# A change to a kernel

A Trainium2 kernel in Tile. Each change is traced through the code before it is run; then its result is given, and at the end why.

## The inputs

From the reference program:

~~~python
D_MODEL = 1024
BATCH = 1
SEQ = 1024
DEPTH = 1
NSA_HEADS = 8
NSA_KV_HEADS = 2
NSA_HEAD_DIM = 64
NSA_GROUP = NSA_HEADS // NSA_KV_HEADS
NSA_WIDTH = NSA_HEADS * NSA_HEAD_DIM
CMP_BLOCK = 32
CMP_STRIDE = 16
SLC_BLOCK = 64
SLC_TOPK = 16
WINDOW = 512
Q_BLOCK = 128
FORCE_SCORE = 1e4
NEG_INF = -1e30
RWKV_HEADS = 8
RWKV_HEAD_DIM = 64
RWKV_WIDTH = RWKV_HEADS * RWKV_HEAD_DIM
DECAY_RANK = 64
ICLR_RANK = 64
VRES_RANK = 32
GATE_RANK = 128
LNX_EPS = 1e-5 * RWKV_HEAD_DIM
D_FF = 2816
CONV_WIDTH = 3
EPS = 1e-6
NSA_Q_COLS = NSA_WIDTH
NSA_KV_COLS = NSA_KV_HEADS * NSA_HEAD_DIM
NSA_GATE_COLS = NSA_HEADS * 3
RWKV_SPLITS = (RWKV_WIDTH, RWKV_WIDTH, RWKV_WIDTH, DECAY_RANK, ICLR_RANK, GATE_RANK)
RWKV_COLS = sum(RWKV_SPLITS)
MERGE_COLS = 2 * D_MODEL
IN_SPLITS = (NSA_Q_COLS, NSA_KV_COLS, NSA_KV_COLS, NSA_KV_COLS, NSA_KV_COLS, NSA_KV_COLS, NSA_KV_COLS, NSA_GATE_COLS, RWKV_COLS, MERGE_COLS)
IN_COLS = sum(IN_SPLITS)
kernel_name = 'nsa_rwkv7_gated_hybrid'
~~~

The reference program's inputs, by name, type and shape:

~~~text
x: float32 [1, 1024, 1024]
norm_mix: float32 [1, 1024]
norm_ffn: float32 [1, 1024]
w_in: float32 [1, 1024, 5144]
qk_gain: float32 [1, 4, 64]
cmp_pe: float32 [1, 2, 32, 64]
cmp_w1: float32 [1, 2, 32, 64, 64]
cmp_w2: float32 [1, 2, 64, 64]
rwkv_mu: float32 [1, 1792]
rwkv_w0: float32 [1, 512]
rwkv_w_up: float32 [1, 64, 512]
rwkv_a0: float32 [1, 512]
rwkv_a_up: float32 [1, 64, 512]
rwkv_g_up: float32 [1, 128, 512]
rwkv_k_k: float32 [1, 512]
rwkv_k_a: float32 [1, 512]
rwkv_r_k: float32 [1, 8, 64]
rwkv_ln_w: float32 [1, 512]
rwkv_ln_b: float32 [1, 512]
vres_v0: float32 [0, 512]
vres_v1: float32 [0, 512, 32]
vres_v2: float32 [0, 32, 512]
proj_nsa: float32 [1, 512, 1024]
proj_rwkv: float32 [1, 512, 1024]
w_out: float32 [1, 1024, 1024]
ffn_up: float32 [1, 1024, 5632]
ffn_conv: float32 [1, 3, 5632]
ffn_down: float32 [1, 2816, 1024]
~~~

## The kernel

This version passes the check below. Parts that the changes do not touch are left out, as marked.

~~~python
from contextlib import ExitStack
import numpy as np
import concourse.bass as bass
import concourse.tile as tile
from concourse import mybir
F32 = mybir.dt.float32
FR = mybir.dt.float32r
F16 = mybir.dt.float16
BF = mybir.dt.bfloat16
AF = mybir.ActivationFunctionType
ALU = mybir.AluOpType
AX = mybir.AxisListType
PSUM = bass.MemoryType.PSUM
DRAM = bass.MemoryType.DRAM
S = 1024
EPS = 1e-6
LNX_EPS = 1e-5 * 64
NEG = -1e30
RATE1 = 1.0
RSH = 22000
RL = (3, 4)
LOL = (0, 0, 0, 0)
HF = 1
T0 = 0
FT0 = ("PP", "MM")
RATE2 = 0.15
NB2, NB4 = 4, 2
SP1 = 3
LB = dict(zk=2, lw=2)
KB = dict(AR=3, GRB=3, X=2, UV=3, BK=2, GA=2, bonus=3)
SOLV = 1
ENG = dict(kk="V", kh="G", ka="G", e1="G", t1="V", c3="V", b1="V", b0="V", yc="V", uv="V", wt="A", tz="G", w1="A", w2="A")
WTAG = "B"
FST = None
RBANK = {"P": [0, 1]}
PF1, PF2, UW, BOFF = 10000, 10000, 300, 500
SOLP = ()
LAG = 1
NMF = 8
PHM = 3
PHA = ()
NZS = 3
KY = (0, 1, 0, 0, 0)
OTAG = "A"
RTAG = "M"
VPA = 3
VPB = 1
VAT = (0, 0, 1)
PKT = "MM"
QPOS = (1, 1)
MARK = (3, 1, 2, 0)
NPOOL = ()
YE = 3
DPS = (12, 6, 6, 6, 6, 9, 12, 12, 12)
DI = 40
KT = 5
GAPS = (1, 1, 3)
SVP = 20000
SVI = 1
NE = 6
WV = (3, 99, 1)
WK = (0, 200)
LV = 20
NEW = 4
TSTEPS = [(0, 0), (0, 1), (1, 1), (2, 2), (2, 3), (3, 3)]
PFD = 3
DSEQ = "nnsnsnsn"
GD = 6
GT = 7
GE = 6
GV = 0
HL = 2
FO = (12, 13, "L", 0, "L", 8, "L", 4, "L")
LY = (3,)
KL = 2
NK = (4, 5, 6, 7, 0, 1, 2, 3)
XT = ("hhi_6", "hlo_5", "hlo_6", "hlo_7")
HT = ("hhi_4", "hlo_4", "hhi_5", "hhi_0", "hhi_7", "hlo_0", "hhi_1", "hlo_1", "hhi_2", "hlo_2", "hhi_3", "hlo_3", "hhi_6",
      "hlo_5", "hlo_6", "hlo_7")
CW = -0.5 * float(np.exp(-0.5))
LN2 = 0.6931471805599453
PAR = {}
_n = 0
for _k, _c in (("norm_mix", 8), ("norm_ffn", 8), ("gain", 4), ("mu", 14), ("w0", 4), ("a0", 4), ("k_k", 4),
               ("k_a", 4), ("r_k", 4), ("ln_w", 4), ("ln_b", 4), ("conv", 132), ("sel", 3)):
    PAR[_k] = (_n, _c)
    _n += _c
NPAR = _n
CST = {}
_n = 0
for _k, _c in (("ident", 128), ("blk", 128), ("mdT", 128), ("meT", 128), ("md", 128), ("me", 128),
               ("mcT", 1024), ("mc", 512), ("gm", 128), ("i64", 64)):
    CST[_k] = (_n, _c)
    _n += _c
NCST = _n
NMB = CST["gm"][0]
def _cols(a):
    return np.ascontiguousarray(a.reshape(-1, 128).T)
def layout(inp):
    f = np.float32
    d = {}
# ... lines 102 to 139 left out
    d["cw2"] = np.ascontiguousarray(inp["cmp_w2"][0])
    p = ar(128)
    blk = (p[:, None] // 64 == p[None, :] // 64).astype(f)
    key, tok = p[:, None], p[None, :]
    mdT = np.where(key > tok, NEG, 0.0)
    meT = np.where(key <= tok, NEG, 0.0)
    n64 = ar(64)
    mcT = np.where(16 * p[:, None] + 31 > ar(S)[None, :], NEG, 0.0)
    mc = mcT[:64].T.reshape(8, 128, 64).transpose(1, 0, 2).reshape(128, 512)
    s64, t64 = p[:, None] % 64, n64[None, :]
    gm = np.concatenate([s64 < t64, s64 <= t64], 1)
    i64 = s64 == t64
    c = {"gm": gm, "i64": i64, "ident": np.eye(128), "blk": blk, "mdT": mdT, "meT": meT, "md": mdT.T, "me": meT.T, "mcT": mcT, "mc": mc}
    d["cst"] = np.ascontiguousarray(np.concatenate([c[k] for k in CST], 1).astype(f))
    return d
def build(tc, D, dbg=None, upto=99):
    nc = tc.nc
    V, A, G, T = nc.vector, nc.scalar, nc.gpsimd, nc.tensor
    dbg = dbg or {}
    def load(t, src):
        return nc.sync.dma_start(t, src)
    with ExitStack() as ctx:
        def pool(name, bufs=1, space=None, stack=ctx, **kw):
            if space is not None:
                kw["space"] = space
            return stack.enter_context(tc.tile_pool(name=name, bufs=bufs, **kw))
        cp = pool("cst")
        pp = pool("ps", 1, PSUM)
        wp = pool("w")
        dr = pool("dram", 1, DRAM)
        cst_f = cp.tile([128, 256], F32, name="cst_f")
        load(cst_f, D["cst"][:, 0:256])
        ident, blk = cst_f[:, 0:128], cst_f[:, 128:256]
        par = cp.tile([128, NPAR], F32, name="par")
        load(par, D["par"])
        def P(name, j=0):
            o = PAR[name][0]
            return par[:, o + j:o + j + 1]
        ones = cp.tile([128, 128], F32, name="ones")
        G.memset(ones, 1.0)
        lnw = cp.tile([128, 1], F32, name="lnw")
        A.preload_act_table_set("natural_log_exp_and_others")
        A.activation(lnw, ones[:, 0:1], AF.Ln)
# ... lines 183 to 192 stand in the diff
            b.append(b.pop(0))
            return pp.tile([128, 512], F32, name="ps" + tag, tag=f"bank{b[-1]}", bufs=1)
        def ktiles(p, name):
            return [p.tile([128, 512], FR, name=f"{name}_{k}", tag=f"{name}_{k}") for k in range(8)]
        hst = [ExitStack(), ExitStack()]
        hhi, hlo = [None, None], [None, None]
        for h in (1, 0):
            hp = pool(f"h{h}", 1, stack=hst[h])
            hhi[h], hlo[h] = ktiles(hp, "hhi"), ktiles(hp, "hlo")
            if h == 1:
                FP = {"h": hp, "f": pool("fill", 1, stack=hst[1])}
            else:
                pst = ExitStack()
                prep = pool("pre", 1, stack=pst, side="right")
        H = [slice(0, 512), slice(512, 1024)]
        def rstd_of(h, pss, rstd):
            A.activation(rstd[:, H[h]], pss, AF.Ln, bias=epst[:, 0:1], scale=1.0 / 1024)
            A.activation(rstd[:, H[h]], rstd[:, H[h]], AF.Exp, scale=-0.5)
        def ks_(t, k):
            return t[k] if isinstance(t, list) else t[:, k]
        def normed(h, xs, gname, rstd, hi, lo, tmp):
            for k in range(8):
                hf = tmp.tile([128, 512], F32, name="hf", bufs=3)
                V.scalar_tensor_tensor(hf, xs[k][:, H[h]], P(gname, k), rstd[:, H[h]], op0=ALU.mult, op1=ALU.mult)
                A.activation(ks_(hi[h], k), hf, AF.Copy)
                (G if k in NPOOL else V).tensor_sub(ks_(lo[h], k), hf, ks_(hi[h], k).bitcast(F32))
        lastw = [None]
        wk = [0]
        def wload(src, nk, pool_=None):
            t_ = pool_ or wp
            n = nk if pool_ else 8
            hi = t_.tile([128, n, 128], FR, name="whi", bufs=2)
            lo = t_.tile([128, n, 128], FR, name="wlo", bufs=2)
            raw = t_.tile([128, n, 128], F32, name="wraw", bufs=2)[:, :nk]
            lastw[0] = load(raw, src).ins
            A.activation(hi[:, :nk], raw, AF.Copy)
            wk[0] += 1
            (V if WK[0] <= wk[0] < WK[1] else G).tensor_sub(lo[:, :nk], raw, hi[:, :nk].bitcast(F32))
            return hi, lo
        lastm = [None]
        def mm3(ps, whi, wlo, xhi, xlo, nk, first=0):
            n = 0
# ... lines 235 to 240 left out
        def mm3s(prods, xhi, xlo, nk, lol=0, ko=None, kl=0):
            for k in range(nk if lol else 0):
                for ps_, w_ in prods:
                    for a in (0, 1):
                        T.matmul(ps_, w_[a][:, k], ks_(xhi, k), start=(k == 0 and a == 0), stop=False)
                        yield
            for k in range(nk if lol else 0):
                for ps_, w_ in prods:
                    T.matmul(ps_, w_[0][:, k], ks_(xlo, k), start=False, stop=(k == nk - 1))
# ... lines 250 to 252 left out
            for ps2, kk in [(prods, ks[:cut_])] + [([p_], ks[cut_:]) for p_ in prods]:
                for k in kk:
                    for a, b in ((0, xhi), (0, xlo), (1, xhi)):
                        for ps_, w_ in ps2:
                            T.matmul(ps_, w_[a][:, k], ks_(b, k), start=(k == ks[0] and a == 0 and b is xhi),
                                     stop=(k == ks[-1] and a == 1))
                            yield
        def run(g):
            if g is not None:
                for _ in g:
                    pass
        def passes(src, xhi, xlo, nk, evac, halves=(0, 1), tag="P"):
            hi, lo = src if isinstance(src, tuple) else wload(src, nk)
            for h in halves:
                pj = ps(tag)
                yield from mm3(pj, hi, lo, xhi[h], xlo[h], nk)
                evac(h, pj)
        def project(*a, **kw):
            run(passes(*a, **kw))
        onsa_d = dr.tile([4, 128, S], F32, name="onsa_d")
        orw_d = [dr.tile([4, 128, 512], F32, name=f"orw_d{h}") for h in range(2)]
        sg_d = dr.tile([16, 128, S], F32, name="sg_d")
        z_d = dr.tile([14, 128, S], F32, name="z_d")
        lw_d = dr.tile([4, 128, S], F32, name="lw_d")
        al_d = dr.tile([4, 128, S], F32, name="al_d")
        ar_d = dr.tile([8, 128, 2, 512], F32, name="ar_d")
        bk_d = dr.tile([8, 128, 4, 4, 64], F32, name="bk_d")
        ad_d = dr.tile([128, 8, 256], F32, name="ad_d")
        rk_d = dr.tile([4, 128, S], F32, name="rk_d")
        np_d = [dr.tile([8, 128, 512], F32, name=f"np_d{h}") for h in range(2)]
        x2_d = [dr.tile([8, 128, 512], F32, name=f"x2_d{h}") for h in range(2)]
        th_d = [dr.tile([22, 128, 512], F32, name=f"th_d{h}") for h in range(2)]
        cvl = cp.tile([128, NE, 2, 2], F32, name="cvl")
        km_d = dr.tile([4, 128, S], F32, name="km_d")
        gt_d = dr.tile([4, 128, S], F32, name="gt_d")
        pd = cp.tile([128, 30], F32, name="pd")
        o = PAR["mu"][0]
        V.tensor_scalar(pd[:, 0:14], par[:, o:o + 14], -1.0, 1.0, op0=ALU.mult, op1=ALU.add)
        o = PAR["w0"][0]
        V.tensor_scalar(pd[:, 14:22], par[:, o:o + 8], 0.5, None, op0=ALU.mult)
        o = PAR["k_a"][0]
        V.tensor_scalar(pd[:, 22:26], par[:, o:o + 4], 0.5, None, op0=ALU.mult)
# ... lines 295 to 301 stand in the diff
        Vs = ap_.tile([128, 8, 2, 130], F16, name="Vs")
        Vw = ap_.tile([128, 8, 2, 130], F16, name="Vw")
        Vc = ap_.tile([128, 1, 2, 130], F16, name="Vc")
        G.memset(Vs[:, :, :, 64:65], 1.0)
        G.memset(Vw[:, :, :, 64:65], 1.0)
        G.memset(Vc, 0.0)
        G.memset(Vc[:, :, :, 64:65], 1.0)
        gat = ap_.tile([128, 8, 24], F32, name="gat")
        with ExitStack() as st:
            xp = pool("x", 1, stack=st)
            W01 = []
            xs = [xp.tile([128, S], F32, name=f"x{k}") for k in range(8)]
            for h in range(2):
                for k in range(8):
                    load(xs[k][:, H[h]], D["xT"][k][:, H[h]])
                W01.append(wload(D["w_t"][h], 8))
            rstd = xp.tile([128, S], F32, name="rstd")
            for h in range(2):
                pss = ps("M")
                for k in range(8):
                    sq = xp.tile([128, 512], F32, name="sq", bufs=3)
                    A.activation(sq, xs[k][:, H[h]], AF.Square)
                    T.matmul(pss, ones, sq, start=(k == 0), stop=(k == 7))
                rstd_of(h, pss, rstd)
                normed(h, xs, "norm_mix", rstd, hhi, hlo, xp)
        kr = [0]
        def ktile(x):
            kr[0] += x == "s"
            t_ = {"s": ("t1", "cum"), "r": ("e2", "BK"), "n": ("km", "kk")}[x][kr[0] % 2]
            return prep.tile([128, 512], F32, name="k" + x, tag=t_, bufs=1)
        def qtile(x):
            return AQ["p"].tile([128, 512], F32, name="q" + x, tag={"s": "nsq", "n": "nsq", "r": "nrs"}[x], bufs=2)
        def rms64(px, n, gcol, out, mk):
            sq = mk("s")
            A.activation(sq[:, :n], px, AF.Square)
            pss = ps(RTAG)
            T.matmul(pss[:, :n], blk, sq[:, :n], start=True, stop=True)
            rs = mk("r")
            A.activation(rs[:, :n], pss[:, :n], AF.Ln, bias=epst[:, 0:1], scale=1.0 / 64)
            A.activation(rs[:, :n], rs[:, :n], AF.Exp, scale=-0.5)
            V.scalar_tensor_tensor(out, px, gcol, rs[:, :n], op0=ALU.mult, op1=ALU.mult)
        WT = D["w_t"]
        kst1, kst2 = {}, {}
        for nm, n in (("s", S), ("w", S), ("c", 128)):
            for g in range(2):
                kst1[nm, g] = ap_.tile([128, n], F16, name=f"k1{nm}{g}")
                kst2[nm, g] = ap_.tile([128, n], F16, name=f"k2{nm}{g}")
        def kstack(nm, br, kh, kl):
            n = kh.shape[1]
            so = PAR["sel"][0] + br
            for g in range(2):
                own = slice(64 * g, 64 * g + 64)
                oth = slice(64 - 64 * g, 128 - 64 * g)
                nc.sync.dma_start(kst1[nm, g][own], kh[own])
                nc.sync.dma_start(kst1[nm, g][oth], kl[own])
                nc.sync.dma_start(kst2[nm, g][own], kh[own])
                V.tensor_copy(kst2[nm, g][oth], par[oth, so:so + 1].to_broadcast([64, n]))
        AQ, pms = {}, []
        def kphase():
            tmp = AQ["k"]
            cl4 = [prep.tile([128, 512], F32, name=f"cl{i}", tag=t_) for i, t_ in enumerate(("km", "kk", "t1", "cum"))]
            n_ = NMB - 256
# ... lines 364 to 370 stand in the diff
                   for kv, tg_ in enumerate((("zk", "lw"), ("zr", "al")))]
            cw2 = tmp.tile([128, 2, 128], F32, name="cw2")
            pe = tmp.tile([128, 2, 16], F32, name="pe")
            load(pe, D["pe"])
            G.memset(cw2, 0.0)
            for g in range(2):
                for kv in range(2):
                    load(cw2[64 * g:64 * g + 64, kv, 64 * g:64 * g + 64], D["cw2"][kv])
            for kv in range(2):
                for j in range(2):
                    load(cw1[kv][j], D["cw1"][kv][:, 8 * j:8 * j + 8])
            kcn = tmp.tile([128, 128], F32, name="kcn")
            G.memset(kcn, 0.0)
            hids = []
            for kv in range(2):
                for g in range(2):
                    for j in range(2):
                        G.tensor_copy(zp[g][:, :, 65 * j:65 * j + 1], pe[:, kv, 8 * j:8 * j + 8][:, :, None])
                def ev(h, pj):
                    for g in range(2):
                        for r in range(2):
                            dst = zp[g][64 * r:64 * r + 64, :, 1 + 32 * h:33 + 32 * h]
                            src = pj[64 * g:64 * g + 64].rearrange("p (n l r) -> p l n r", l=8, r=2)[:, :, :, r]
                            if r == g:
                                A.activation(dst, src, AF.Copy)
                            else:
                                V.tensor_copy(dst, src)
                project(W01[kv], hhi, hlo, 8, ev, tag="PB"[kv])
                yield KY[kv]
                ph = ps("A")
                for l in range(16):
                    j, c = divmod(l, 8)
                    for g in range(2):
                        T.matmul(ph[64 * g:64 * g + 64, j:j + 64], cw1[kv][j][:, c], zp[g][:, c, 2 * j:2 * j + 64],
                                 start=(l == 0), stop=(l == 15), skip_group_check=True)
                cb_ = tmp.tile([128, 1], F32, name="cvb", bufs=2)
                A.activation(cb_, ph[:, 0:1], AF.Copy)
                V.tensor_add(cb_, cb_, ph[:, 64:65])
                hid = tmp.tile([128, 63], F32, name="hid", bufs=2)
                V.tensor_scalar(hid, ph[:, 1:64], cb_, None, op0=ALU.add)
                th = tmp.tile([128, 63], F32, name="th")
                A.activation(th, hid, AF.Exp, scale=-1.0)
                V.tensor_scalar(th, th, 1.0, None, op0=ALU.add)
                V.reciprocal(th, th)
                V.tensor_mul(hid, th, hid)
                hids.append(hid)
            for kv, hid in enumerate(hids):
                if kv == 0:
# ... lines 419 to 421 left out
                    kch = tmp.tile([128, 128], F16, name="kch")
                    kcl = tmp.tile([128, 128], F16, name="kcl")
# ... lines 424 to 432 left out
            for nm, br, wi, gi in (("s", 0, 2, 2), ("w", 1, 3, 3)):
                if br:
                    qproj(0, "A", ktile)
                kh = tmp.tile([128, S], F16, name="kh")
                kl = tmp.tile([128, S], F16, name="kl")
# ... lines 438 to 442 left out
                project(WT[wi], hhi, hlo, 8, ev, tag="PB"[br])
                kstack(nm, br, kh, kl)
                yield KY[2 + br]
        def vnat():
# ... lines 447 to 467 left out
            V.tensor_scalar(gat, gat, 1.0, None, op0=ALU.add)
# ... lines 469 to 471 left out
        def qproj(i, tag="P", mk=None):
            mk = mk or qtile
            qh = AQ["q"].tile([128, S], F16, name="qh", bufs=2)
            ql = AQ["q"].tile([128, S], F16, name="ql", bufs=2)
            def ev(h, pj):
                qn = mk("n")
                rms64(pj, 512, P("gain", 0), qn, mk)
# ... lines 479 to 481 left out
                V.tensor_sub(ql[:, H[h]], qn, qh[:, H[h]])
            project(WT[4 + i], hhi, hlo, 8, ev, tag=tag)
            qpair[i] = (qh, ql)
        def attention():
            AQ["q"] = pool("attq", 1, stack=ast, side="right")
            for i in range(2):
                m = AQ["q"].tile([128, 8, 128], F16, name=f"Mt{i}")
                G.memset(m, 0.0)
                Mt.append(m)
            kst = ExitStack()
            AQ["k"] = pool("ktmp", 1, stack=kst, side="right")
            yield from kphase()
            yield KY[4]
            for i in range(4):
                qh, ql = qpair.pop(i)
                for g in range(2):
                    head = 4 * g + i
                    own = slice(64 * g, 64 * g + 64)
                    oth = slice(64 - 64 * g, 128 - 64 * g)
                    qd = AQ["q"].tile([128, S], F16, name="qd", bufs=3)
                    q2 = AQ["q"].tile([128, S], F16, name="q2", bufs=3)
                    nc.sync.dma_start(qd[own], qh[own])
                    nc.sync.dma_start(qd[oth], qh[own])
                    nc.sync.dma_start(q2[own], ql[own])
                    if (g, 0) == QPOS and i < 3:
                        qproj(i + 1)
                    mp = AQ["q"].tile([128, 2, 3, 8], F32, name="mp", bufs=2)
                    G.memset(mp[:, 1], -3.0e38)
                    for br, nm in ((0, "s"), (1, "w")):
                        for t in range(8):
                            lo_ = 0 if br == 0 else max(0, t - 4)
                            nb = t + 1 - lo_
                            tk = slice(t * 128, t * 128 + 128)
                            for x, b0 in enumerate(range(0, nb, 4)):
                                b1 = min(nb, b0 + 4)
                                extra = []
                                if b1 == nb:
                                    extra.append((nb - 1, "md"))
                                if br == 1 and t >= 4 and b0 == 0:
                                    extra.append((0, "me"))
                                pm = ps("M")
                                pmi = T.matmul(pm[:, 0:(b1 - b0) * 128], qd[:, tk],
                                         kst1[nm, g][:, (lo_ + b0) * 128:(lo_ + b1) * 128],
# ... lines 525 to 531 stand in the diff
                            vnat()
                            kst.close()
                            AQ["p"] = pool("attp", 1, stack=ast, side="right")
                        yield 0.4
                    if (g, 1) == QPOS and i < 3:
                        qproj(i + 1)
                    pm = ps("M")
# ... lines 539 to 545 stand in the diff
                    V.tensor_scalar(mx, mx, -4.0e6, -1.0 / 64, op0=ALU.max, op1=ALU.mult)
                    M = Mt[(2 * i + g) % 2]
                    mo = oth.start
                    V.tensor_copy(M[:, :, mo:mo + 3], mx.rearrange("p b t -> p t b"))
                    V.tensor_sub(M[:, :, mo + 3:mo + 6], mx.rearrange("p b t -> p t b"), M[:, :, mo:mo + 3])
                    for h in range(2):
                        pm = ps("M")
                        for t in range(4):
                            T.matmul(pm[:, t * 128:t * 128 + 128], M[:, 4 * h + t], identh, start=(t == 0),
                                     stop=(t == 3), skip_group_check=True)
                        A.activation(q2[oth, H[h]], pm[oth], AF.Copy)
                    if g == 0:
                        onat = AQ["p"].tile([128, 8, 128], F32, name="onat", bufs=2)
                    for br, nm in ((0, "s"), (1, "w"), (2, "c")):
                        vt = (Vs, Vw, Vc)[br]
                        nkey = 128
                        for h in range(2):
                            po = ps("B")
                            pov = po[:, 0:260].rearrange("p (t c) -> p t c", c=65)
                            first = True
                            kbs = range(1) if br == 2 else range(0 if br == 0 else max(0, 4 * h - 4), 4 * h + 4)
                            for kb in kbs:
                                t0 = 4 * h if br == 2 else max(kb, 4 * h)
                                t1 = 4 * h + 4 if br != 1 else min(kb + 5, 4 * h + 4)
                                ks = slice(kb * 128, kb * 128 + nkey)
                                b0 = 4 * h
                                rg = slice((t0 - b0) * 128, (t1 - b0) * 128)
                                tg = slice(t0 * 128, t1 * 128)
                                extra = []
                                if br == 2:
                                    extra.append((rg, C("mcT")[:, tg]))
                                else:
                                    if t0 == kb:
                                        extra.append((slice((kb - b0) * 128, (kb - b0 + 1) * 128), C("mdT")))
                                    if br == 1 and t1 == kb + 5:
                                        extra.append((slice((kb + 4 - b0) * 128, (kb + 5 - b0) * 128), C("meT")))
                                pa = ps("A")
                                ins = T.matmul(pa[0:nkey, rg], kst1[nm, g][:, ks], qd[:, tg], start=True, stop=False)
# ... lines 584 to 590 stand in the diff
                                pl = AQ["p"].tile([128, 512], F16, name="pl", bufs=3)
                                A.activation(ph[0:nkey, rg], pa[0:nkey, rg], AF.Exp, scale=0.125)
                                A.activation(pf[0:nkey, rg], pa[0:nkey, rg], AF.Exp, scale=0.125)
                                V.tensor_sub(pl[0:nkey, rg], pf[0:nkey, rg], ph[0:nkey, rg])
                                for t in range(t0 - b0, t1 - b0):
                                    tk = slice(t * 128, t * 128 + 128)
                                    T.matmul(pov[:, t, :], ph[0:nkey, tk], vt[0:nkey, kb, g, 0:65],
                                             start=first, stop=False, skip_group_check=True)
                                    first = False
                                    T.matmul(pov[:, t, 0:64], ph[0:nkey, tk], vt[0:nkey, kb, g, 65:129],
                                             start=False, stop=False, skip_group_check=True)
                                    T.matmul(pov[:, t, :], pl[0:nkey, tk], vt[0:nkey, kb, g, 0:65],
                                             start=False, stop=True, skip_group_check=True)
                            cf = AQ["p"].tile([128, 4], F32, name="cf", bufs=3)
                            gi = (head * 3) + (1, 2, 0)[br]
                            V.scalar_tensor_tensor(cf, pov[:, :, 64], 1e-30, gat[:, 4 * h:4 * h + 4, gi],
                                                   op0=ALU.max, op1=ALU.mult)
                            V.reciprocal(cf, cf)
                            dst = onat[:, 4 * h:4 * h + 4, 64 * g:64 * g + 64]
                            cbr = cf[:, :, None].to_broadcast([128, 4, 64])
                            if br == 0:
                                V.tensor_tensor(dst, pov[:, :, 0:64], cbr, op=ALU.mult)
                            else:
                                ot = AQ["p"].tile([128, 4, 64], F32, name="ot", bufs=2)
                                V.tensor_tensor(ot, pov[:, :, 0:64], cbr, op=ALU.mult)
                                G.tensor_add(dst, dst, ot)
                            yield (0.6, 0.6, 0.15)[br]
                for h in range(2):
                    pt = ps(OTAG)
                    for t in range(4):
                        T.transpose(pt[:, t * 128:t * 128 + 128], onat[:, 4 * h + t], ident)
                    oT = AQ["p"].tile([128, 512], F32, name="oT", bufs=1)
                    A.activation(oT, pt, AF.Copy)
                    nc.sync.dma_start(onsa_d[i][:, H[h]], oT)
                    if "oT" in dbg:
                        nc.sync.dma_start(dbg["oT"][i][:, H[h]], oT)
        def zproj(gi):
            last = FP["f"].tile([128, 1], F32, name="zlast", bufs=2)
            def ev(h, pj):
                z = FP["f"].tile([128, 512], F32, name="zs", bufs=NZS)
                A.activation(z, pj, AF.Copy, scale=pd[:, gi:gi + 1])
                V.scalar_tensor_tensor(z[:, 1:512], pj[:, 0:511], P("mu", gi), z[:, 1:512],
                                       op0=ALU.mult, op1=ALU.add)
                if h == 0:
                    A.activation(last, pj[:, 511:512], AF.Copy)
                else:
                    V.scalar_tensor_tensor(z[:, 0:1], last, P("mu", gi), z[:, 0:1], op0=ALU.mult, op1=ALU.add)
                nc.sync.dma_start(z_d[gi][:, H[h]], z)
            yield from passes(WT[8 + gi], hhi, hlo, 8, ev)
# ... lines 640 to 645 left out
        kb_ = cp.tile([128, 1], F32, name="kbias")
        G.memset(kb_, 15.0 * LN2)
        rmask = prep.tile([128, 8, 64], BF, name="rmask")
        G.memset(rmask, 1.0)
        G.memset(rmask[:, :, 0:1], 0.0)
        sc_all = cp.tile([128, 8, 3, 4], F32, name="sc_all")
# ... lines 652 to 664 left out
        def nproj(*ms):
# ... lines 666 to 674 left out
            for h in range(2):
# ... lines 676 to 678 left out
                for m in ms:
                    V.scalar_tensor_tensor(sg[m, h], sg[m, h], 1.0, pj[m], op0=ALU.add, op1=ALU.mult)
# ... lines 681 to 697 left out
        def gated(ms, h, hi, lo, s1, yt, pool_=None):
            ws, pj = [], []
            for m, s_ in zip(ms, s1):
                ws.append(wload(D["p_rwkv"][m], 4, pool_))
# ... lines 702 to 704 left out
                pj.append(ps("PB"[h]))
            with tc.issue_after(ob["wl"]) if h and ms[0] >= GD else ExitStack():
                yield from mm3s(list(zip(pj, ws)), hi, lo, 4, LOL[1]) if len(ms) > 1 else mm3(pj[0], *ws[0], hi, lo, 4)
            for p_, s_, y_ in zip(pj, s1, yt):
                with tc.issue_after(ob["nl"]) if h and ms[0] >= GE else ExitStack():
                    V.scalar_tensor_tensor(s_, s_, 1.0, p_, op0=ALU.add, op1=ALU.mult)
# ... lines 711 to 713 left out
        def ysplit(m):
# ... lines 715 to 720 left out
            ob.setdefault("yh", []).append(hi)
            ob.setdefault("yl", []).append(lo)
# ... lines 723 to 732 left out
        def wout0(m):
# ... lines 734 to 738 left out
            V.scalar_tensor_tensor(xr, pj, 0.5, xr, op0=ALU.mult, op1=ALU.add)
            nc.sync.dma_start(x2_d[0][m], xr)
            ob.setdefault("xr", []).append(xr)
# ... lines 742 to 750 left out
        def norm0():
# ... lines 752 to 761 left out
            for n, k in enumerate(NK):
# ... lines 763 to 772 left out
                los.append(V.tensor_sub(lo[k], t, hi[k].bitcast(F32)).ins)
# ... lines 774 to 776 left out
        def ffn0(i, tags="PP", gate=None, evac=None):
            uv, us, ws, pjs = [], [], [], []
            for o in range(2):
                us.append(FP["f"].tile([128, 512], F32, name="fu", bufs=3))
                ws.append(wload(D["f_up"][22 * o + i], 8))
                pjs.append(ps(tags[o]))
# ... lines 783 to 793 left out
            V.scalar_tensor_tensor(th, th, 1.0, uv[0], op0=ALU.add, op1=ALU.mult)
            V.scalar_tensor_tensor(th, th, 0.5, uv[1], op0=ALU.mult, op1=ALU.mult)
            nc.sync.dma_start(th_d[0][i], th)
        def evict(i, o, pj, u, evac):
            ci = 22 * o + i
            with tc.issue_after(evac) if evac is not None else ExitStack():
                A.activation(u, pj, AF.Copy, scale=P("conv", 88 + ci))
                A.activation(cvl[:, i, o], pj[:, 510:512], AF.Copy)
                for d in (1, 2):
                    V.scalar_tensor_tensor(u[:, d:512], pj[:, 0:512 - d], P("conv", 44 * (2 - d) + ci), u[:, d:512],
                                           op0=ALU.mult, op1=ALU.add)
# ... lines 805 to 814 left out
        def prelude(j, h):
# ... lines 816 to 822 left out
            kk, t1, cum, e2 = (tl(n_) for n_ in ("kk", "t1", "cum", "e2"))
            G.tensor_scalar(kk, zk, P("k_k", j), 0.0, op0=ALU.mult, op1=ALU.add)
            A.activation(t1, kk, AF.Square)
            V.tensor_tensor_scan(cum, rmask.rearrange("p c s -> p (c s)"), lw, 0.0, op0=ALU.mult, op1=ALU.add)
# ... lines 827 to 842 left out
            E("t1").tensor_mul(zr, zr, km)
            nc.sync.dma_start(rk_d[j][:, H[h]], zr)
            BK = prep.tile([128, 4, 4, 64], F32, name="BK", bufs=1)
# ... lines 846 to 848 left out
            T.matmul(pk, blk, t1, start=True, stop=True)
            V.tensor_scalar(t1, pk, 1e-24, None, op0=ALU.max)
            A.activation(t1, t1, AF.Ln, scale=float(2.0 ** 30))
            A.activation(t1, t1, AF.Exp, scale=-0.5, bias=kb_)
            E("kk").tensor_mul(kk, kk, t1)
# ... lines 854 to 856 left out
            E("b0").tensor_tensor(BK[:, :, 0:4:3, :], c2(al), c2(cum), op=ALU.mult)
# ... lines 858 to 875 left out
        def loraproj():
# ... lines 877 to 884 left out
            whi = [pt("lhi0", "t1"), pt("lhi1", "cum"), FP["f"].tile([128, 512], FR, name="lhi2", tag="yx")]
# ... lines 886 to 893 left out
            for h in range(2):
# ... lines 895 to 900 left out
                for q in range(3):
                    x = xs_[q]
                    t = FP["f"].tile([128, 512], F32, name="lx", tag="fu", bufs=3)
                    if q == 2:
                        load(t, z_d[13][:, H[h]])
                        A.activation(t, t, AF.Tanh, scale=0.5)
                        V.tensor_scalar(t, t, 0.5, 0.5, op0=ALU.mult, op1=ALU.add)
# ... lines 908 to 918 left out
                for j in range(4):
                    jc = slice(j * 128, j * 128 + 128)
                    for q in range(3):
# ... lines 922 to 932 left out
                        else:
# ... lines 934 to 936 left out
                            if q == 1:
                                t2 = FP["f"].tile([128, 512], F32, name="zs", bufs=NZS)
                                G.tensor_scalar(t2, t, pd[:, 22 + j:23 + j], pd[:, 26 + j:27 + j], op0=ALU.mult,
                                                op1=ALU.add)
                                nc.sync.dma_start(km_d[j][:, H[h]], t2)
                            G.tensor_scalar(t, t, c_, c_, op0=ALU.mult, op1=ALU.add)
# ... lines 943 to 1005 left out
        banks["C"] = banks["B"]
# ... lines 1007 to 1018 left out
        for j in range(4):
            G.tensor_scalar(blkr[:, j], blk, P("r_k", j), 0.0, op0=ALU.mult, op1=ALU.add)
# ... lines 1021 to 1035 left out
        def tr4(tag, fn):
            pt = ps(tag)
            for p in range(4):
                T.transpose(pt[:, p * 128:p * 128 + 128], fn(p), ident)
            return pt
        loaded = {}
        def prefetch(n):
            AR = nm("AR", (128, 2, 512), KB["AR"])
            BK = nm("BK", (128, 4, 4, 64), KB["BK"])
            t1, zv = nm("t1"), nm("zv")
# ... lines 1046 to 1048 left out
            load(j4(t1), jts(rk_d, n))
            loaded[n] = AR, BK, t1, zv
        solved = {}
        def solve(k):
# ... lines 1053 to 1062 left out
            for s_ in range(31):
                w_, r_ = 31 - s_, s_ + 1
                tv = tp[:, 0:r_ * w_].rearrange("p (r w) -> p r w", w=w_)
                V.tensor_tensor(tv, TT[:, 0:r_, s_:s_ + 1].to_broadcast([128, r_, w_]),
                                AT[:, s_:s_ + 1, s_ + 1:32].to_broadcast([128, r_, w_]), op=ALU.mult)
                V.tensor_tensor(TT[:, 0:r_, s_ + 1:32], TT[:, 0:r_, s_ + 1:32], tv, op=ALU.add)
# ... lines 1069 to 1073 left out
        def front(n):
            U = {"n": n, "sc": sc_all[:, n]}
            AR, BK, t1, zv = loaded.pop(n)
# ... lines 1077 to 1081 left out
            for p2 in range(2):
# ... lines 1083 to 1091 left out
                for hd in range(2):
                    pv = pg[hd].rearrange("p (u o c) -> p u o c", u=2, o=2)
                    for g_, dst in ((0, GA), (1, GR)):
                        mk = gmask[:, 64 * g_:64 * g_ + 64][:, None, None, :].to_broadcast([128, 2, 2, 64])
                        d_, s_ = dst[:, 2 * p2:2 * p2 + 2, hd], pv[:, :, :, 64 * g_:64 * g_ + 64]
                        if ENG.get("gm%d" % g_, "V") == "V":
                            V.tensor_tensor(d_, s_, mk, op=ALU.mult)
                        else:
                            A.activation(d_, s_, AF.Copy)
                            G.tensor_tensor(d_, d_, mk, op=ALU.mult)
# ... lines 1102 to 1134 left out
            for j in range(4):
                jc = slice(128 * j, 128 * j + 128)
                T.matmul(pb[:, jc], blkr[:, j], t1[:, jc], start=True, stop=True)
# ... lines 1138 to 1142 left out
        def back(U):
            n, sc = U["n"], U["sc"]
            AR, GRB, X, UV, GA = (U[k] for k in ("AR", "GRB", "X", "UV", "GA"))
# ... lines 1146 to 1149 left out
            def once(*key):
                r = key not in st_
                st_.add(key)
# ... lines 1153 to 1173 left out
            pa = [ps("A"), ps("A")]
            for u in range(8):
                for o in range(2):
                    T.matmul(pa[u // 4][B64[o], (u % 4) * 128:(u % 4) * 128 + 128], Td[B64[o], u], X[B64[o], u],
                             start=True, stop=True)
            Wt = b2((128, 8, 64), "Wt")
            for i in range(2):
                pv = pa[i].rearrange("p (u c) -> p u c", c=128)
# ... lines 1182 to 1188 left out
            for p in range(4):
                for hd in range(2):
                    for o in range(2):
                        br, u = B64[o], 2 * p + hd
                        T.matmul(pq[o][B64[hd], p * 128:p * 128 + 128], Wt[br, u], GRB[br, p, hd, o],
                                 start=True, stop=True)
            for o in range(2):
                cs = slice(o, 8, 2)
                pv = pq[o].rearrange("p (c x) -> p c x", x=128)
                V.tensor_tensor(QE[:, cs, 64:128], pv[:, :, 64:128], i64[:, None, :].to_broadcast([128, 4, 64]),
                                op=ALU.add)
                V.tensor_tensor(QE[:, cs, 0:64], pv[:, :, 0:64], c64(AR[:, 1])[:, cs], op=ALU.add)
# ... lines 1201 to 1203 left out
            for o in range(2):
                for p in range(4):
                    for hd in range(2):
                        T.matmul(pS[o][B64[hd], p * 64:p * 64 + 64], GRB[:, p, hd, o, 64:128],
                                 UV[o][:, 2 * p + hd], start=once("S", o, hd), stop=(o == 0 and n == 0),
                                 skip_group_check=True)
# ... lines 1210 to 1214 left out
            for o in range(2):
                if o or n:
                    for p in range(4):
                        for hd in range(2):
                            T.matmul(pS[o][B64[hd], p * 64:p * 64 + 64], QE[B64[hd], 2 * p + o, 64:128],
                                     St[B64[hd], o, p], start=False, stop=True, skip_group_check=True)
# ... lines 1221 to 1225 left out
            for hd in range(2):
                pY = ps("C")
                for c in range(8):
                    p, o = divmod(c, 2)
                    T.matmul(pY[B64[o], p * 64:p * 64 + 64], GRB[:, p, hd, o, 0:64], UV[o][:, 2 * p + hd],
                             start=once("Y", hd, o), stop=(o == 0 and n == 0), skip_group_check=True)
                for c in range(8):
                    p, o = divmod(c, 2)
                    if o or n:
                        T.matmul(pY[B64[o], p * 64:p * 64 + 64], QE[B64[hd], c, 0:64], St[B64[hd], o, p],
                                 start=False, stop=True, skip_group_check=True)
# ... lines 1237 to 1250 left out
            pt = tr4("C", lambda p: yc[:, p * 128:p * 128 + 128])
# ... lines 1252 to 1340 left out
        with ExitStack() as st:
# ... lines 1342 to 1344 left out
            for m in range(8):
                def ev(h, pj):
                    V.scalar_tensor_tensor(x2[m], pj, 0.5, x2[m], op0=ALU.mult, op1=ALU.add)
# ... lines 1348 to 1357 left out
            for k in range(8):
                hf = tf("T4%s%d" % ("hl"[k // 4], k % 4)).tile([128, 512], F32, name=f"hf{k}", tag="T4%s%d" % ("hl"[k // 4], k % 4)) if HF else tp_.tile([128, 512], F32, name="hf", bufs=4)
                h2f.append(hf)
# ... lines 1361 to 1373 left out
        def taps(u, o, i, h, pj, prev):
            ci = 22 * o + i
            a_ = A.activation(u, pj, AF.Copy, scale=P("conv", 88 + ci))
            for d in (1, 2):
                cw_ = P("conv", 44 * (2 - d) + ci)
                V.scalar_tensor_tensor(u[:, d:512], pj[:, 0:512 - d], cw_, u[:, d:512], op0=ALU.mult, op1=ALU.add)
                if h:
                    V.scalar_tensor_tensor(u[:, 0:d], prev(d), cw_, u[:, 0:d], op0=ALU.mult, op1=ALU.add)
            return a_.ins
        def silu(i, h, ua, ub):
# ... lines 1384 to 1386 left out
            V.scalar_tensor_tensor(th, th, 1.0, ua, op0=ALU.add, op1=ALU.mult)
# ... lines 1388 to 1394 left out
        def tprep(k):
# ... lines 1396 to 1411 left out
            t1 = diff(1, f12, summed(0, k), "fu")
            yield
            split(3, t3)
            split(1, t1)
            t2 = diff(2, f22, t1, "fu")
# ... lines 1417 to 1428 left out
        def split8(raw, ph, pl, th, tl, ks=slice(0, 8), e=None, **kw):
            e = e or G
            hi = ph.tile([128, 8, 128], FR, name=th, **kw)
            lo = pl.tile([128, 8, 128], FR, name=tl, **kw)
# ... lines 1433 to 1461 left out
        for i in range(NE):
# ... lines 1463 to 1470 left out
            for o in range(2):
                n = 2 * i + o + PFD
                if n < 2 * NE:
                    wq.append(wslot(D["f_up"][22 * (n % 2) + n // 2]))
# ... lines 1475 to 1480 left out
                us.append(u)
# ... lines 1482 to 1488 left out
        def prod(bank, w, o_, xs_, start):
            n = 0
            for k, wi, xi in [(k, 0, x_) for k in range(4) for x_ in (0, 1)] + [(k, 1, 0) for k in range(4)]:
                T.matmul(bank, w[wi][:, o_ + k], xs_[k][xi], start=start and n == 0, stop=n == 11,
                         skip_group_check=True)
# ... lines 1494 to 1509 left out
        for i in range(NE, 22):
            g_ = prep_up(i + 1) if i < 21 else iter([None] * 4)
            pa, pb, pc, pd_ = ps("P"), ps("M"), ps("A"), ps("B")
            prod(pa, w["a"], 0, b11, True)
            p1 = tmp("p1", "zs", NZS)
            A.activation(p1, pa, AF.Copy)
# ... lines 1516 to 1518 left out
            prod(pa, w["a"], 4, b21, False)
# ... lines 1520 to 1527 left out
            taps(u[0][0], 0, i, 0, pa, None)
# ... lines 1529 to 1531 left out
            taps(u[0][1], 0, i, 1, pc, lambda d: pa[:, 512 - d:512])
# ... lines 1533 to 1549 left out
        def flush(keep=0):
            while len(todo) > keep:
                todo.pop(0)()
        def pset(n):
            r = []
            for _ in range(n):
# ... lines 1556 to 1558 left out
                r.append([tf(t).tile([128, 512], FR, name="hh" + t[2], tag=t) for t in tags])
# ... lines 1560 to 1569 left out
        def plain(i0):
            hd_, wd_ = [], []
            for i in (i0, i0 + 1):
# ... lines 1573 to 1578 left out
                hd_.append(hs)
                w = slot()
                cut(w, wraw(D["f_dn"][i]), V if i >= LV else G)
                wd_.append(w)
# ... lines 1583 to 1599 left out
        def combined(i0, first, last):
            B, W = [], []
            for kp in range(2):
                bt = []
                for x in range(2):
                    i = i0 + 2 * x + kp
                    for h in range(2):
                        t = hp2.tile([128, 512], F32, name="thq", tag=f"{('h2hi', 'h2lo')[x]}_{4 + 2 * kp + h}")
                        load(t, th_d[h][i])
                        bt.append(t)
                B.append(bt)
            for kp in range(2):
                W.append([wraw(D["f_dn"][i0 + 2 * x + kp]) for x in range(2)])
# ... lines 1613 to 1618 left out
            def sums(n_):
                for kp in range(2):
# ... lines 1621 to 1625 left out
                    def wsum(kp=kp):
# ... lines 1627 to 1630 left out
                        elif n_ == 1:
                            V.tensor_sub(u, ss[kp][0], w1[:, lo4])
                        elif n_ == 2:
# ... lines 1634 to 1694 left out
        def merge(part):
            for j in range(4):
                a_, b_, d_, e_ = (sacc[n_, j] for n_ in "abde")
# ... lines 1698 to 1704 left out
                def m3(b_=b_, e_=e_):
                    V.tensor_add(b_, b_, e_)
                def m4(j=j, b_=b_, d_=d_, e_=e_):
                    V.tensor_add(acc[j, 1], acc[j, 1], b_)
                    G.tensor_add(d_, d_, e_)
# ... lines 1710 to 1712 left out
        for c in DSEQ:
            if c == "n":
                seq.append(plain(i0))
                i0 += 2
            else:
                seq.append(combined(i0, "s" not in DSEQ[:len(seq)], "s" not in DSEQ[len(seq) + 1:]))
# ... lines 1719 to 1725 left out
        for n in range(len(seq)):
# ... lines 1727 to 1731 left out
            elif DSEQ[n] == "n":
# ... lines 1733 to 1753 left out
~~~

## The check

Each version is built for the chip and then run in the instruction-level simulator with its race detector on. The run must end, and the outputs must be finite and agree with the reference within bounds. A version can fail by a data race, a semaphore race, a deadlock, NaN or inf, wrong values, a read of memory that it has not written, or a refusal by the build. The simulator fills memory that was never written with NaN and refuses most reads of bytes that still belong to an earlier tile. Tile gives a tile its slot at its first write; tiles of one tag take their slots in the order in which the code first writes them, while other ready work may be reordered; a deadlock over slots is found when the kernel is built. The race detector takes semaphore waits and drains, with what follows from them, as order. Queue order serves between TensorE's matmuls and transposes, except in the row-tile case below; on another engine it does not order a compute instruction's write after an earlier compute instruction's read, whatever the distance. It also counts as data races, when nothing orders them, two engines on one PSUM bank and 32-partition quadrant, reads included; two matmuls from different row tiles of one tiling mode into one bank and quadrant; and two Pool instructions in which different Q7 cores both read or both write the same 16 partitions, the cores being counted from each operand's start partition. A wait on an engine's compute instruction covers its earlier compute instructions. Most reads of SBUF or PSUM bytes last written under another tensor's name are refused, padding included.

## Change 1, to the kernel above

~~~diff
--- before.py
+++ after.py
@@ -183,10 +183,10 @@
         epst = cp.tile([128, 2], F32, name="epst")
         G.memset(epst[:, 0:1], EPS)
         G.memset(epst[:, 1:2], LNX_EPS)
-        identb = cp.tile([128, 128], BF, name="identb")
-        V.tensor_copy(identb, ident)
         identh = cp.tile([128, 128], F16, name="identh")
         V.tensor_copy(identh, ident)
+        identm = cp.tile([128, 128], F16, name="identm")
+        V.tensor_scalar(identm, ident, 60000.0, None, op0=ALU.mult)
         banks = {"P": [0, 1], "M": [2, 3], "A": [4, 5], "B": [6, 7]}
         def ps(tag):
             b = banks[tag]
@@ -295,7 +295,7 @@
         V.tensor_scalar(pd[:, 26:30], par[:, o:o + 4], -0.5, 1.0, op0=ALU.mult, op1=ALU.add)
         ast = ExitStack()
         ap_ = pool("att", 1, stack=ast, side="right")
-        cb = ap_.tile([128, NMB - 256], BF, name="cb")
+        cb = ap_.tile([128, NMB - 256], F16, name="cb")
         def C(name):
             o, n = CST[name]
             return cb[:, o - 256:o - 256 + n]
@@ -364,7 +364,7 @@
             for i in range(4):
                 w_ = min(512, n_ - 512 * i)
                 load(cl4[i][:, :w_], D["cst"][:, 256 + 512 * i:256 + 512 * i + w_])
-                G.tensor_scalar(cb[:, 512 * i:512 * i + w_], cl4[i][:, :w_], 1.0, 0.0, op0=ALU.mult, op1=ALU.add)
+                G.tensor_scalar(cb[:, 512 * i:512 * i + w_], cl4[i][:, :w_], 6.0e-26, 0.0, op0=ALU.mult, op1=ALU.add)
             z = tmp.tile([128, 2240], F32, name="zp", tag="wnl")
             zp = [z[:, 528 * g:528 * g + 528].rearrange("p (l n) -> p l n", n=66) for g in range(2)]
             cw1 = [[prep.tile([128, 8, 64], F32, name=f"cw1{kv}{j}", tag=t_) for j, t_ in enumerate(tg_)]
@@ -525,7 +525,7 @@
                                          start=True, stop=not extra)
                                 pms.append(pmi.ins)
                                 for j, (b, mk) in enumerate(extra):
-                                    T.matmul(pm[:, (b - b0) * 128:(b - b0) * 128 + 128], identb, C(mk),
+                                    T.matmul(pm[:, (b - b0) * 128:(b - b0) * 128 + 128], identm, C(mk),
                                              start=False, stop=(j == len(extra) - 1))
                                 V.reduce_max(mp[:, x, br, t:t + 1], pm[:, 0:(b1 - b0) * 128], axis=AX.X)
                         if (i, g, br) == VAT:
@@ -539,7 +539,7 @@
                     for t in range(8):
                         T.matmul(pm[:, t * 64:t * 64 + 64], qd[:, t * 128:t * 128 + 128], kst1["c", g][:, 0:64],
                                  start=(t == 0), stop=False, skip_group_check=True)
-                    T.matmul(pm, identb, C("mc"), start=False, stop=True, skip_group_check=True)
+                    T.matmul(pm, identm, C("mc"), start=False, stop=True, skip_group_check=True)
                     V.reduce_max(mp[:, 0, 2, :], pm.rearrange("p (t n) -> p t n", n=64), axis=AX.X)
                     mx = AQ["q"].tile([128, 3, 8], F32, name="mx", bufs=2)
                     V.tensor_max(mx, mp[:, 0], mp[:, 1])
@@ -584,7 +584,7 @@
                                 mark.setdefault((i, g, br, h), ins.ins)
                                 T.matmul(pa[0:nkey, rg], kst2[nm, g][:, ks], q2[:, tg], start=False, stop=not extra)
                                 for j, (er, mk) in enumerate(extra):
-                                    T.matmul(pa[0:nkey, er], identb[0:nkey, 0:nkey], mk, start=False,
+                                    T.matmul(pa[0:nkey, er], identm[0:nkey, 0:nkey], mk, start=False,
                                              stop=(j == len(extra) - 1))
                                 pf = AQ["p"].tile([128, 512], F32, name="pf", bufs=3)
                                 ph = AQ["p"].tile([128, 512], F16, name="ph", bufs=3)
~~~

### Trace

1. The diff, hunk by hunk.
 - Constants: `identb` (bf16 [128,128], pool `cst`) goes. `identm` (F16, same shape) comes, written by `V.tensor_scalar(identm, ident, 60000.0, None, op0=ALU.mult)` after the `identh` copy.
 - `cb` changes from BF to F16, same shape [128, NMB - 256].
 - `kphase`: the factor of the Pool conversion from `cl4` to `cb` changes from 1.0 to 6.0e-26.
 - Key-max loop: the stationary operand of the `md`/`me` mask matmul becomes `identm` (banks of tag "M").
 - Compressed max: the `mc` matmul takes `identm` (bank of tag "M").
 - Value pass: the `mdT`/`meT`/`mcT` matmul takes `identm[0:nkey, 0:nkey]` (banks of tag "A").

2. Space and names. `identb` took 128 × 2 = 256 bytes per partition, and `identm` takes the same. NMB is the offset of `gm`: 128·6 + 1024 + 512 = 2304, so `cb` has 2048 columns, 4096 bytes under either dtype. Growth is zero. Does anything still name `identb`? The three printed readers all change. No other printed line uses it; left-out lines are marked as parts the changes do not touch. `identh` keeps its writer and its use against `M`.

3. Who writes `identm` before the first read? VectorE writes all 128 columns in one instruction, from `ident = cst_f[:, 0:128]`, loaded by DMA. The first reader is a TensorE matmul in `attention`. Both name the tile, so Tile records the read-after-write. It has its own name and a single slot in `cst`, so no other tile's bytes are involved. The VectorE neighbours are `V.tensor_copy(identh, ident)` and the `pd` computations; none write `identm` or `ident`.

4. Is the new VectorE operand legal? Input fp32 SBUF, output F16 SBUF, an fp32 immediate, second scalar None: the form with one immediate and None also appears, with an F32 output, in `V.tensor_scalar(pd[:, 14:22], ..., 0.5, None, op0=ALU.mult)`. The output stays in SBUF, so the 4-byte PSUM write rule does not enter. In F16 60000 lies between 32768 and 65504, spacing 32; 60000 / 32 = 1875 exactly. No overflow, and the off-diagonal entries are 0.

5. The Pool conversion. Trips i = 0..3: `w_ = min(512, 2048 - 512*i)` = 512 each time, so columns 0:512 up to 1536:2048 of `cb` are all written, from DRAM columns 256 to 2303. These are `mdT`, `meT`, `md`, `me`, `mcT`, `mc`, nothing else. So does the scaling corrupt a non-mask constant? `ident` and `blk` sit below column 256, and `gm` and `i64` start at 2304; neither goes through `cb`. Closed by the range.

6. The value. The masks hold 0 or NEG = -1e30. 6.0e-26 is a normal fp32 immediate, far above 1.2e-38. -1e30 × 6e-26 = -6e4 with a relative error near 1e-7, about 0.01; rounded to spacing 32 it is -60000, finite. Zero stays zero, plus 0.0. Without the factor F16 would overflow to -inf and 0 × inf in the matmul would be NaN; with the factor every entry is finite. The rounding happens after the multiplication: the Trainium skill says ordinary elementwise arithmetic on this engine is computed in fp32.

7. The matmul product. `identm.T @ C(mk)` gives, at (m, n), 60000 × mask[m, n]: 0 where allowed, -3.6e9 where masked, and the other 127 terms are ±0. The accumulation is fp32 in PSUM, so -3.6e9 is representable and allowed scores get exactly 0 added. Both operands are F16, like the `qd` × `kst1` products of the same group. Start and stop flags and ranges are unchanged, so the bank and `has_written` behaviour is unchanged: the first matmul of the group still has start=True and the mask one start=False.

8. Is -3.6e9 negative enough in the maxima? Branch 0, t = 0: nb = 1, one block, `md` on it; the diagonal key is allowed, so the maximum is a real score. Middle trip, br 1, t = 4: lo_ = 0, nb = 5, the x = 0 group holds blocks 0–3 with `me` on block 0, and x = 1 holds block 4 with `md`. Last, t = 7: lo_ = 3, nb = 5, the same pattern. Each row has its own token among the allowed keys, so a masked entry cannot win unless a real score is below about -3.6e9, which normed q and k do not approach.

9. Compressed branch, tokens 0..30: key 0 ends at 31 > tok, so every key is masked. Formerly the maximum was about -1e30; now it is -3.6e9 plus a small score. The next line is `V.tensor_scalar(mx, mx, -4.0e6, -1.0 / 64, op0=ALU.max, op1=ALU.mult)`: both are below -4e6 and both clamp to it, giving 62500. Into F16 `M` it rounds to 62496 with a remainder of 4, finite as before. Does the x = 1 slot matter? `mp[:, 1]` is -3.0e38, so `tensor_max` takes slot 0.

10. The value pass for those tokens. The row bias goes in through `kst2` and `q2`; the `sel` values are left out, but a clamp of -4e6 stored over -64 implies a shift near +4e6. Sum: -3.6e9 + 4e6 = about -3.596e9; times 0.125 is -4.5e8; Exp gives 0. Does the smaller mask let weights leak? The margin over 4e6 is a factor of 900, so no. `ph` and `pf` are 0 and `pl` is 0. The sum at `pov[:, :, 64]` is 0, lifted by `1e-30, ... op0=ALU.max`, so the reciprocal stays finite and the product is 0, as before.

11. Masked keys in ordinary rows: -3.6e9 plus a score and a bias of score size; exp gives 0. Keys 63 and above in `mcT`: 16·63 + 31 = 1039 > 1023, always masked, so the full 128-key contraction stays clean. Could a rounded fp32 sum near 3.6e9 (spacing 256) harm an allowed entry? Allowed entries never hold that value, because the columns and partitions are separate elements.

12. Ordering. The matmuls keep their banks, quadrants and K = 128 row tile. `cb` keeps its Pool writer and TensorE readers, `identm` has a single writer, and no wait or pool goes away. Slot order by tag is unchanged apart from one tile swapped in a pool of single slots.

13. Weighing. No step found a fault. The riskiest new access is the F16 mask itself: an overflow would bring NaN, and too small a penalty would bring wrong values. The factor 6.0e-26 closes the first, and the clamp at -4.0e6 with the 900-fold margin closes the second. The forecast is a pass, with left-out users of `identb` as the only residual doubt.

Verdict before the run: it passes the check (chance of passing: 94 in 100).

### Result

The version passed the check. It also gave the right result on a Trainium2 chip.

## Why change 1 passed

A near version produced NaN or inf:

~~~text
NonfiniteError: dt.float32@psA_1320_set:[[512, 128], [1, 512]]_acted has 2 nonfinite elements, 0.0030517578125%
~~~

From that version to this one:

~~~diff
--- before.py
+++ after.py
@@ -55,6 +55,4 @@
 DI = 40
 KT = 5
-SEL = 1
-TTR = 0
 GAPS = (1, 1, 3)
 SVP = 20000
@@ -577,5 +575,5 @@
                                 if br == 2:
                                     extra.append((rg, C("mcT")[:, tg]))
-                                elif not SEL:
+                                else:
                                     if t0 == kb:
                                         extra.append((slice((kb - b0) * 128, (kb - b0 + 1) * 128), C("mdT")))
@@ -595,14 +593,4 @@
                                 A.activation(pf[0:nkey, rg], pa[0:nkey, rg], AF.Exp, scale=0.125)
                                 V.tensor_sub(pl[0:nkey, rg], pf[0:nkey, rg], ph[0:nkey, rg])
-                                keep = []
-                                if SEL and br < 2 and t0 == kb:
-                                    keep.append((kb, 1, 0))
-                                if SEL and br == 1 and t1 == kb + 5:
-                                    keep.append((kb + 4, -1, -1))
-                                for e_ in (ph, pl):
-                                    for b, sg_, of in keep:
-                                        bk_ = e_[:, (b - b0) * 128:(b - b0) * 128 + 128]
-                                        G.affine_select(bk_, bk_, pattern=[[sg_, 128]], base=of, channel_multiplier=-sg_,
-                                                        compare_op=ALU.is_ge, fill=0.0)
                                 for t in range(t0 - b0, t1 - b0):
                                     tk = slice(t * 128, t * 128 + 128)
~~~

The risky place is the exponential in the value pass. The row shift carried by `q2` and `kst2` comes from `mp`, a maximum over allowed keys only, so a masked key may score far above it. What keeps `pa` safe is the matmul `identm[0:nkey, 0:nkey], mk`, issued before `AF.Exp`: 60000 × -60000 = -3.6e9 goes onto every masked entry, while allowed entries get 0. After `scale=0.125` the exponential is 0. `6.0e-26` brings NEG to -6e4, inside F16, so no inf times 0 can arise.

The near version set `SEL = 1`, and `elif not SEL` kept `mdT` and `meT` out of `extra`. `AF.Exp` then ran on unmasked scores, and `affine_select` would have cleared them only afterwards. The message names a tensor `psA_1320_set` with suffix `_acted` and 2 nonfinite elements: 2 of 128 × 512 = 65536 is the printed 0.0030517578125%. That fits an activation reading a tag "A" bank. Likely the exponential itself overflowed; the message does not say whether it was the one for `ph` or for the fp32 `pf`. The deciding rule comes from the code and the message: the mask must act before the exponential, because the check refuses nonfinite values on the way.

The trace in hindsight. Steps 6, 7 and 11 decide it: the mask is -60000 in F16, -3.6e9 in PSUM, and the exponential of a masked score is 0. Recounted: NMB = 2304, 2048 columns in `cb`, 3.6e9 / 4e6 = 900, 62500 rounds to 62496 with remainder 4.

Step 10 rests on the left-out `sel` values, inferred from the -1/64 factor. The trace did not spell out that an unmasked future score could overflow the exponential; step 11 covers it through the zero result. The pass settles the doubt over left-out users of `identb`, and it shows that the smaller mask is enough for these inputs; the separate chip run says the same there.

To carry over. When a softmax mask's dtype or scale changes, check that each factor is finite in the new dtype and that the product, added before the exponential, still outweighs the row shift. If the shift is a maximum over allowed keys only, masking after the exponential leaves an overflow open.
